# A change to a kernel

A Trainium2 kernel in Tile. Each change is traced through the code before it is run; then its result is given, and at the end why.

## The inputs

From the reference program:

~~~python
D_MODEL = 1024
BATCH = 1
SEQ = 256
DEPTH = 1
DA_HEADS = 8
DA_HEAD_DIM = 64
DA_V_DIM = 2 * DA_HEAD_DIM
DA_QK_W = DA_HEADS * 2 * DA_HEAD_DIM
DA_V_W = DA_HEADS * DA_V_DIM
Q_BLOCK = 128
DIL_PAIRS = ((128, 1), (512, 4), (2048, 16))
DIL_HEADS_PER_GROUP = 4
DIL_HEADS = DIL_HEADS_PER_GROUP * len(DIL_PAIRS)
DIL_HEAD_DIM = 64
DIL_W = DIL_HEADS * DIL_HEAD_DIM
DIL_OUT_W = DIL_HEADS_PER_GROUP * DIL_HEAD_DIM
N_BRANCH = 2
IN_COLS = 2 * DA_QK_W + DA_V_W + 3 * DIL_W + N_BRANCH * D_MODEL
ROPE_THETA = 500000.0
ROT_DIM = 16
D_FF = 2816
EPS = 1e-6
NEG = -1e30
N_META = 16
D_HY = 512
HY_GROUPS = 8
HY_SHORT = 3
HY_EMB = 33
HY_BANDS = (HY_EMB - 1) // 2
HY_FFN = 64
HY_TARGET = 1e-2
HY_DECAY_HI = 0.3
HY_DECAY_LO = 1.5
D_RG = 1024
RG_HEADS = 8
RG_HEAD_DIM = D_RG // RG_HEADS
RG_CONV = 4
RG_C = 8.0
PEER_HEADS = 8
N_KEYS = 128
N_EXPERTS = N_KEYS * N_KEYS
D_KEY = 256
D_HALF = D_KEY // 2
PEER_TOPK = 16
PEER_CHUNK = 16
D_IN = 3 * D_HY + 2 * D_RG + 2 * D_MODEL
def setup_inputs(seed=0):
    out = dict(first_inputs(seed))
    for name, value in second_inputs(seed + 1).items():
        if name != "x":
            out[name + "_2"] = value
    return out
def setup_inputs(seed=0):
    import zlib
    import numpy as np
    out = dict(_drawn_inputs(seed))
    spreads = {}
    factors = {'g_final_2': 8.287,
     'g_mix_2': 2.815,
     'b_gate_2': 7.675,
     'hy_conv_b_2': 2.895,
     'hy_b1_2': 2.889,
     'hy_freq_2': 8.0,
     'rg_gate_b_2': 27.47,
     'g_ffn_2': 30.728,
     'rg_conv_b_2': 6.03}
    for name, (base, spread) in spreads.items():
        noise = np.random.default_rng([zlib.crc32(name.encode()), seed]).standard_normal(out[name].shape)
        drawn = base * np.exp(spread * noise) if base else spread * noise
        out[name] = __import__('jax').numpy.asarray(drawn.astype(out[name].dtype))
    for name, factor in factors.items():
        out[name] = (out[name] * factor).astype(out[name].dtype)
    return out
~~~

## The kernel

This version passes the check below. Parts that the changes do not touch are left out, as marked.

~~~python
import math
from contextlib import ExitStack
from itertools import chain
import numpy as np
import concourse.bass as bass
from concourse import mybir
from concourse._compat import with_exitstack
F32 = mybir.dt.float32
F32R = mybir.dt.float32r
BF16 = mybir.dt.bfloat16
I32 = mybir.dt.int32
U32 = mybir.dt.uint32
AF = mybir.ActivationFunctionType
ALU = mybir.AluOpType
AX = mybir.AxisListType
PSUM = bass.MemoryType.PSUM
D = 1024
T = 256
META = 16
L = T + META
NFF = 22
EPS = 1e-6
NEG = -1e30
THETA = 500000.0
LAG = 6
HALVES = (slice(0, 512), slice(512, 1024))
FREE_ACC, FREE_MM = ("tr", "tr", "acc", "acc"), ("tr", "tr", "mm", "mm")
DA_SCALE = 0.125
LAM_INIT = 0.8 - 0.6 * math.exp(-0.3 * 0)
TC = ((0, 91), (91, 91), (182, 90))
NF = L + 1
FC = 91
RAW, NH, NL, AHEAD = 3, 4, 4, 4
MAGIC = 12582912.0
INV2PI = float(np.float32(1.0 / (2.0 * math.pi)))
TWO_PI = 2.0 * math.pi
PI_A = float(np.float32(6.28125))
PI_B = float(np.float32(TWO_PI - 6.28125))
PI_C = float(np.float32(TWO_PI - 6.28125 - float(np.float32(TWO_PI - 6.28125))))
PRE1, PREM, PRE2, MIX, FFN = range(5)
POST1, POSTM, POST2, FINAL = range(4)
def _col_blocks(w, nk, per):
    k, c = w.shape
    a = w.reshape(nk, 128, c // (128 * per), per, 128).transpose(2, 1, 3, 0, 4)
    return a.reshape(-1, 128, 1024)
def _row_blocks(w):
    return w.reshape(-1, 128, 1024)
def _ffn_stream(w_gu, w_down):
    gu = _col_blocks(w_gu, 8, 1)
    dn = _row_blocks(w_down)
    out = []
    for j in range(NFF):
        out += [gu[j], gu[NFF + j]]
        if j:
            out.append(dn[j - 1])
    out.append(dn[NFF - 1])
    return out
GATES_A = 2
MIX_ORDER = [(0, 0), (0, 1), (0, 2), (1, 0), (1, 1), (1, 2)]
# ... lines 60 to 94 left out
COLS = {}
def _columns(a):
    parts = []
    n = 0
    def put(name, x):
        nonlocal n
        COLS[name] = n
        n += x.shape[1]
        parts.append(x.astype(np.float32, copy=False))
    def chan(x):
        return np.ascontiguousarray(x.reshape(-1, 128).T)
    def pad(x):
        return np.concatenate([x, np.zeros((128 - x.shape[0], x.shape[1]), np.float32)], axis=0)
# ... lines 108 to 127 left out
def _constants():
# ... lines 129 to 142 left out
    for win, dil in ((128, 1), (512, 4), (2048, 16)):
        ok = ((q - k) % dil == 0) & (np.abs(q - k) <= win // 2)
        masks.append(np.where(ok, 0.0, NEG))
    mk = np.stack(masks).reshape(3, 2, 128, T).transpose(2, 0, 1, 3)
    c["masks"] = np.ascontiguousarray(mk).astype(ml_dtypes.bfloat16)
# ... lines 148 to 176 left out
def host_layout(a):
# ... lines 178 to 188 left out
    d["skip"] = a["hy_skip_2"]
    d["gate_w"] = np.ascontiguousarray(a["rg_gate_w_2"][0].reshape(32, 128, 128).transpose(1, 0, 2))
    d["keys"] = np.ascontiguousarray(a["peer_keys_2"][0].reshape(16, 128, 128).transpose(2, 0, 1))
    d.update(_constants())
    return d
class Stream:
    def __init__(self, nc, pool, srcs):
        self.nc, self.pool = nc, pool
        self.src = [s[i] for s in srcs for i in range(s.shape[0])]
        self.raw, self.out = {}, {}
        self.loaded = self.done = self.used = 0
        self.pool_every = 0
    def load_to(self, n):
        while self.loaded < min(n, len(self.src)):
            t = self.pool.tile([128, 1024], F32, tag="raw", name="raw", bufs=RAW)
            self.nc.sync.dma_start(t, self.src[self.loaded])
            self.raw[self.loaded] = t
            self.loaded += 1
    def split_to(self, n):
        nc = self.nc
        while self.done < min(n, len(self.src)):
# ... lines 210 to 212 left out
            h = self.pool.tile([128, 1024], F32R, tag="wh", name="wh", bufs=NH)
            lo = self.pool.tile([128, 1024], F32R, tag="wl", name="wl", bufs=NL)
            nc.scalar.copy(h, raw)
            eng = nc.gpsimd if self.pool_every and i % self.pool_every == 0 else nc.vector
            eng.tensor_tensor(lo, raw, h.bitcast(F32), op=ALU.subtract)
            self.out[i] = (h, lo)
            self.done += 1
            self.load_to(i + 1 + RAW)
    def next(self, ahead=AHEAD):
        i = self.used
        self.used += 1
        self.split_to(i + ahead)
        return self.out.pop(i)
class Pump:
    def __init__(self):
        self.active = []
    def add(self, gen):
        self.active.append(gen)
    def step(self):
        for g in list(self.active):
            try:
                next(g)
            except StopIteration:
                self.active.remove(g)
    def drain(self):
        while self.active:
            self.step()
@with_exitstack
def body(ctx, tc, a, o, upto=99):
    nc = tc.nc
    ctx.enter_context(tc.manual_schedule())
    P0 = ctx.enter_context(tc.tile_pool(name="p0", bufs=1))
    PS = ctx.enter_context(tc.tile_pool(name="ps", bufs=1, space=PSUM))
    ws = Stream(nc, P0, [a["ws"], a["us"], a["vs"]])
    pump = Pump()
    def psum(tag):
        return PS.tile([128, 512], F32, tag=tag, name=tag, bufs={"mm": 2, "acc": 3, "od": 1, "tr": 2}[tag])
    def accs():
        return [psum("acc"), psum("acc"), psum("acc"), psum("od")]
    def cols(name, i=0, n=1):
        k = COLS[name] + i
        return col_t[:, k:k + n]
    def mm3(out, lh, ll, rh, rl, start, stop):
        nc.tensor.matmul(out, lh, rh, start=start, stop=False)
        nc.tensor.matmul(out, lh, rl, start=False, stop=False)
        nc.tensor.matmul(out, ll, rh, start=False, stop=stop)
    def gemm_w(out, w, xs, nk=8, base=0):
        h, lo = w
        for n in range(nk):
            sl = slice((base + n) * 128, (base + n + 1) * 128)
            mm3(out, h[:, sl], lo[:, sl], xs[0][n], xs[1][n], n == 0, n == nk - 1)
    def gemm_rows(acc, w, xh, xl, start, stop):
        h, lo = w
        for tt in range(2):
            ts_ = slice(tt * 128, tt * 128 + 128)
            for hf in range(2):
                cs = slice(hf * 512, hf * 512 + 512)
                mm3(acc[2 * tt + hf], xh[:, ts_], xl[:, ts_], h[:, cs], lo[:, cs], start, stop)
    def split(h, lo, src, eng=None):
        nc.scalar.copy(h, src)
        (eng or nc.vector).tensor_tensor(lo, src, h.bitcast(F32), op=ALU.subtract)
    xctx = ctx.enter_context(ExitStack())
    PX = xctx.enter_context(tc.tile_pool(name="px", bufs=1))
    ident = P0.tile([128, 128], F32, name="ident")
    col_t = P0.tile([128, a["cols"].shape[1]], F32, name="col_t")
    nhalf = P0.tile([128, 16], F32, name="nhalf")
    hT = P0.tile([128, 8, L], F32R, tag="hT", name="hT")
    lT = P0.tile([128, 8, L], F32R, tag="lT", name="lT")
    x = PX.tile([128, 2, D], F32, name="x")
# ... lines 282 to 287 left out
    def gain(i, pool):
        g = pool.tile([128, D], F32, tag="gain", name="gain", bufs=1)
        nc.gpsimd.dma_start(g, a["gains"][i:i + 1, :].to_broadcast([128, D]))
        return g
    xs_all = ([hT[:, k, :] for k in range(8)], [lT[:, k, :] for k in range(8)])
    xs_x = ([hT[:, k, META:L] for k in range(8)], [lT[:, k, META:L] for k in range(8)])
    def inv_root(r, s, eps):
        p, n = r.shape
        nc.gpsimd.tensor_scalar(r, s, eps, None, op0=ALU.add)
        nc.gpsimd.tensor_tensor(r, r, nhalf[:p, :n], op=ALU.pow)
    def row_sum(pool, src, p=128):
        sq = pool.tile([128, D], F32, tag="junk", name="junk", bufs=1)
        r = pool.tile([128, 1], F32, tag="rstd", name="rstd", bufs=4)
        nc.scalar.activation(sq[:p], src, AF.Square, scale=1.0 / 32.0, accum_out=r[:p])
        return r[:p]
    def finish(acc, ops):
        for n, i in ((0, 0), (0, 1), (0, 2), (1, 0), (1, 1), (0, 3), (1, 2), (1, 3)):
            (h, lo), xh, xl = ops[n]
            ts_, cs = slice(i // 2 * 128, i // 2 * 128 + 128), slice(i % 2 * 512, i % 2 * 512 + 512)
            mm3(acc[i], xh[:, ts_], xl[:, ts_], h[:, cs], lo[:, cs], False, n == 1)
    def half_sums(pool, src, factor=1.0, junk=None):
        sq = pool.tile([128, D], F32, tag="junk", name="junk", bufs=1) if junk is None else junk
        ss = pool.tile([128, 2], F32, tag="ssq2", name="ssq2", bufs=2)
        for hf, sl in enumerate(HALVES):
            nc.scalar.activation(sq[:, sl], src(sl), AF.Square, scale=1.0 / (32.0 * factor), accum_out=ss[:, hf:hf + 1])
        return ss
    def rstd(pool, ss, factor=1.0):
        r = pool.tile([128, 1], F32, tag="rstd", name="rstd", bufs=4)
        nc.gpsimd.tensor_scalar(r, ss[:, 0:1], ss[:, 1:2], EPS / (factor * factor), op0=ALU.add, op1=ALU.add)
        nc.gpsimd.tensor_tensor(r, r, nhalf[:, :1], op=ALU.pow)
        return r
    def residual(pool, acc, g, factor):
# ... lines 320 to 325 left out
        for tt in range(2):
            ss.append(half_sums(pool, lambda sl: acc[2 * tt + sl.start // 512], factor))
            ys.append(pool.tile([128, D], F32, tag="xn", name="xn", bufs=2))
        for tt in range(2):
# ... lines 330 to 334 left out
    def norm_x(pool, gi, tags, early=lambda: None):
        ss = [half_sums(pool, lambda sl: x[:, tt, sl]) for tt in range(2)]
        pts = [psum(t) for t in tags]
        for tt in range(2):
            r = rstd(pool, ss[tt])
            y = pool.tile([128, D], F32, tag="xn", name="xn", bufs=2)
# ... lines 341 to 349 left out
    def evac_norm(src, k, gi, c0, n):
        h, lo = hT[:, k, c0:c0 + n], lT[:, k, c0:c0 + n]
        g = cols("g_pre", gi * 8 + k)
        nc.scalar.activation(h, src, AF.Copy, scale=g)
        nc.vector.scalar_tensor_tensor(lo, src, g, h.bitcast(F32), op0=ALU.mult, op1=ALU.subtract)
    def norm_meta(pool, gi):
        meta = pool.tile([META, D], F32, name="meta")
# ... lines 357 to 371 left out
    def ffn(pool, gpost, gi, tags):
        acc = accs()
        hs = {}
        def down(j):
            ah, al = hs.pop(j)
            gemm_rows(acc, ws.next(), ah, al, j == 0, j == NFF - 1)
        for j in range(NFF):
# ... lines 379 to 381 left out
            s = pool.tile([128, T], F32, tag="silu", name="silu", bufs=2)
            nc.scalar.activation(s, pt[:, :T], AF.Silu)
            av = pool.tile([128, T], F32, tag="av", name="av", bufs=2)
            nc.vector.tensor_tensor(av, s, pt[:, T:], op=ALU.mult)
            ah = pool.tile([128, T], F32R, tag="ah", name="ah", bufs=3)
            al = pool.tile([128, T], F32R, tag="al", name="al", bufs=3)
# ... lines 388 to 396 left out
    def dump():
        for tt in range(2):
            nc.sync.dma_start(o[tt * 128:(tt + 1) * 128, :], x[:, tt, :])
    def range_reduce(pool, out, arg, shift, shape):
        k = pool.tile(shape, F32, tag="rr_k", name="rr_k", bufs=1)
        nc.vector.tensor_scalar(k, arg, INV2PI, shift / TWO_PI, op0=ALU.mult, op1=ALU.add)
        nc.vector.tensor_scalar(k, k, MAGIC, None, op0=ALU.add)
        nc.vector.tensor_scalar(k, k, -MAGIC, None, op0=ALU.add)
        nc.vector.scalar_tensor_tensor(out, k, -PI_A, arg, op0=ALU.mult, op1=ALU.add)
        nc.vector.scalar_tensor_tensor(out, k, -PI_B, out, op0=ALU.mult, op1=ALU.add)
        nc.vector.scalar_tensor_tensor(out, k, -PI_C, out, op0=ALU.mult, op1=ALU.add)
        if shift:
            nc.vector.tensor_scalar(out, out, shift, None, op0=ALU.add)
        nc.vector.tensor_scalar(out, out, 3.1415925, -3.1415925, op0=ALU.min, op1=ALU.max)
    mctx = ctx.enter_context(ExitStack())
    MC = mctx.enter_context(tc.tile_pool(name="mc", bufs=1))
    swapm = MC.tile([128, 128], F32, name="swapm")
    identb = MC.tile([128, 128], BF16, name="identb")
    masks = MC.tile([128, 3, 2, T], BF16, name="masks")
    posi = MC.tile([128, T], I32, name="posi")
    ropeC = MC.tile([128, T], F32, name="ropeC")
    ropeS = MC.tile([128, T], F32, name="ropeS")
    ones = MC.tile([64, 128], F32, name="ones")
    lprod = MC.tile([64, 2], F32, name="lprod")
    lexp = MC.tile([128, 2], F32, name="lexp")
    nlam = MC.tile([128, 1], F32, name="nlam")
    def mixer_tables(FP):
# ... lines 424 to 427 left out
        ang = FP.tile([128, T], F32, name="ang")
# ... lines 429 to 448 left out
    def first_splits():
        ws.pool_every = 2
        ws.split_to(2)
        ws.pool_every = 0
    with tc.tile_pool(name="ffn1", bufs=1) as FP:
# ... lines 454 to 458 left out
    with tc.tile_pool(name="mix", bufs=1) as MP:
        va = MP.tile([128, 2, D], F32, tag="va", name="va")
        ov = MP.tile([128, 2, 8, 128], F32, name="ov")
        oaH = MP.tile([128, 8, T], F32R, name="oaH")
        oaL = MP.tile([128, 8, T], F32R, name="oaL")
        vz = MP.tile([128, 2, 12, 128], F32, name="vz")
        kdiag = [MP.tile([128, 2, T], F32, name=f"kdiag{i}") for i in range(3)]
# ... lines 466 to 469 left out
        acc = accs()
        for k in range(8):
            gemm_rows(acc, ws.next(), hT[:, k, META:L], lT[:, k, META:L], k == 0, k == 7)
        for tt in range(2):
            for hf in range(2):
                sl = slice(hf * 512, hf * 512 + 512)
                if hf:
                    nc.scalar.copy(va[:, tt, sl], acc[2 * tt + hf])
                else:
                    nc.vector.tensor_copy(va[:, tt, sl], acc[2 * tt + hf])
        def qk_block(tag):
            pt = psum("mm")
            gemm_w(pt[:, :T], ws.next(), xs_x)
            t = MP.tile([128, T], F32, tag=tag, name=tag, bufs=2)
            nc.scalar.copy(t, pt[:, :T])
            return t
        def rope_pair(qs, ks, res):
# ... lines 487 to 493 left out
            m2 = MP.tile([128, 2, T], F32, tag="m2", name="m2", bufs=1)
            nc.vector.tensor_tensor(m2, sw.rearrange("p (a t) -> p a t", a=2),
                                    ropeS[:, None, :].to_broadcast([128, 2, T]), op=ALU.mult)
            qr = MP.tile([128, T], F32, tag="qr", name="qr", bufs=2)
# ... lines 498 to 500 left out
            for c in range(2):
                ps_ = slice(c * 64, c * 64 + 64)
                nc.vector.tensor_tensor(kd[ps_, c, :], ks[ps_], m2[ps_, 1], op=ALU.add)
            res.append((qr, kd))
            yield
        def scores(qr, kd, mask):
            out = []
            for qt in range(2):
                sc = psum("acc")
                if mask is not None:
                    nc.tensor.matmul(sc, identb, masks[:, mask, qt][:, None, :].to_broadcast([128, 2, T]),
                                     start=True, stop=False)
                nc.tensor.matmul(sc, qr[:, qt * 128:qt * 128 + 128], kd.rearrange("p a t -> p (a t)"),
                                 start=mask is None, stop=True)
                out.append(sc.rearrange("p (a t) -> p a t", a=2))
            return out
        def exps(sc, e, mx, nb, ls):
            for qt in range(2):
                nc.vector.tensor_reduce(mx[:, qt, :], sc[qt], axis=AX.X, op=ALU.max)
                nc.vector.tensor_scalar(nb[:, qt, :], mx[:, qt, :], -DA_SCALE, None, op0=ALU.mult)
                for c in range(2):
                    nc.scalar.activation(e[:, qt, c, :], sc[qt][:, c, :], AF.Exp, bias=nb[:, qt, c:c + 1],
                                         scale=DA_SCALE, accum_out=ls[:, qt, c:c + 1])
        def transpose4(src):
            pt = psum("tr")
            v = pt.rearrange("p (k q) -> p k q", k=2)
            for qt in range(2):
                for kc in range(2):
                    nc.tensor.transpose(v[:, kc, qt * 128:qt * 128 + 128],
                                        src[:, qt, kc * 128:kc * 128 + 128], ident)
            return v
        def diff_head(h, qs, ks):
# ... lines 533 to 537 left out
            e = MP.tile([128, 2, 2, T], F32, tag="e", name="e", bufs=2)
            mx = MP.tile([128, 2, 2], F32, tag="mx", name="mx", bufs=2)
            nb = MP.tile([128, 2, 2], F32, tag="nb", name="nb", bufs=2)
            ls = MP.tile([128, 2, 2], F32, tag="ls", name="ls", bufs=2)
# ... lines 542 to 552 left out
            aT = MP.tile([128, 2, T], F32, tag="aT", name="aT", bufs=2)
# ... lines 554 to 561 left out
            nc.vector.tensor_copy(ov[:, :, h, :], pv[:, :T].rearrange("p (q e) -> p q e", q=2))
            heads_done.append(h)
        heads_done = []
        lock = []
        def subln():
            while len(heads_done) < 8:
                yield
            sq = MP.tile([128, 2, 8, 128], F32, tag="big", name="sq", bufs=1)
            ss = MP.tile([128, 2, 8], F32, name="ss")
# ... lines 571 to 580 left out
            for c in range(4):
                sl = (slice(None), c // 2, slice(4 * (c % 2), 4 * (c % 2) + 4))
                nc.gpsimd.tensor_tensor(ov[sl], ov[sl], ss[sl][:, :, None].to_broadcast([128, 4, 128]), op=ALU.mult)
                yield
            while lock[:1] != [0]:
                yield
            for i in range(4):
# ... lines 588 to 606 left out
        odH = MP.tile([128, 2, T], F32R, name="odH")
        odL = MP.tile([128, 2, T], F32R, name="odL")
        dl = {}
        def dil_scores(s, g, qs, ks):
# ... lines 611 to 616 left out
            if g == 0:
                dl[s] = (MP.tile([128, 3, 2, 2, T], F32, tag="big2", name="ed", bufs=1),
                         MP.tile([128, 3, 2, 2], F32, tag="mxd", name="mxd", bufs=2),
                         MP.tile([128, 3, 2, 2], F32, tag="nbd", name="nbd", bufs=2),
                         MP.tile([128, 3, 2, 2], F32, tag="lsd", name="lsd", bufs=2))
# ... lines 622 to 626 left out
            m = MP.tile([128, 2, 2], F32, tag="md", name="md", bufs=2)
# ... lines 628 to 636 left out
            for gg in range(3):
                for c in range(2):
                    for qt in range(2):
                        eng = nc.vector if qt else nc.gpsimd
                        eng.tensor_scalar(e[:, gg, qt, c, :], e[:, gg, qt, c, :], mx[:, gg, qt, c:c + 1],
                                          None, op0=ALU.mult)
                yield
            yield
            while s and lock[:1] != [2]:
                yield
            od = psum("od")
            vs, es = {}, {}
            for n in range(8):
                if 1 <= n <= 6:
                    es[n - 1] = MP.tile([128, 2, T], F32, tag="eT", name="eT", bufs=2)
# ... lines 652 to 664 left out
        def gate_blocks(c0, c1):
            if not sg:
                sg.extend(MP.tile([128, 8, T], F32, tag=t, name=f"sg_{t}") for t in ("va", "big"))
            for c in range(c0, c1):
                for i in range(2):
                    pt = psum("mm")
                    gemm_w(pt[:, :T], ws.next(), xs_x)
                    if i:
                        nc.scalar.copy(sg[i][:, c, :], pt[:, :T])
                    else:
                        nc.vector.tensor_copy(sg[i][:, c, :], pt[:, :T])
                    pump.step()
# ... lines 677 to 699 left out
                        nc.scalar.copy(dst[:, :, :, c, c * 64:c * 64 + 64], pv[:, :, :, c, :])
                gate_blocks(0, GATES_A)
        gate_blocks(GATES_A, 8)
        nc.scalar.activation(sg[0], sg[0], AF.Sigmoid)
        nc.scalar.activation(sg[1], sg[1], AF.Sigmoid)
        oxs = ([oaH[:, k, :] for k in range(8)], [oaL[:, k, :] for k in range(8)])
        dxs = ([odH[:, k, :] for k in range(2)], [odL[:, k, :] for k in range(2)])
        ws.pool_every = 2
        for c in range(8):
            pt = psum("mm")
            gemm_w(pt[:, :T], ws.next(), oxs)
            nc.vector.tensor_tensor(sg[0][:, c, :], pt[:, :T], sg[0][:, c, :], op=ALU.mult)
            pump.step()
        pump.drain()
        ws.pool_every = 0
        merged = []
        def merge_out():
            c, m = merged.pop(0)
            split(hT[:, c:c + 2, META:L], lT[:, c:c + 2, META:L], m)
        for b in range(4):
            if b % 2 == 0:
                w = ws.next()
            pt = psum("acc")
            for j in range(2):
                gemm_w(pt[:, j * T:j * T + T], w, dxs, nk=2, base=2 * (2 * (b % 2) + j))
            c = 2 * b
            m = MP.tile([128, 2, T], F32, tag="xn", name="mg", bufs=2)
            nc.vector.tensor_tensor(m, pt.rearrange("p (a t) -> p a t", a=2), sg[1][:, c:c + 2, :], op=ALU.mult)
            nc.gpsimd.tensor_tensor(m, m, sg[0][:, c:c + 2, :], op=ALU.add)
            merged.append((c, m))
            if b:
                merge_out()
        merge_out()
        acc = accs()
        g = gain(POSTM, MP)
        for k in range(6):
            gemm_rows(acc, ws.next(), hT[:, k, META:L], lT[:, k, META:L], k == 0, False)
        finish(acc, [(ws.next(AHEAD - n), hT[:, k, META:L], lT[:, k, META:L]) for n, k in enumerate((6, 7))])
        residual(MP, acc, g, 1.0)
        norm_x(MP, PRE2, FREE_ACC)
    mctx.close()
    if upto == 2:
        return dump()
    hctx = ctx.enter_context(ExitStack())
    PH = hctx.enter_context(tc.tile_pool(name="ph", bufs=1))
    dft = PH.tile([91, 2, 3, NF], F32, name="dft")
    idft = PH.tile([91, 2, 3, T], F32, name="idft")
    spec = PH.tile([91, 2, 3, 512], F32, name="spec")
    nc.gpsimd.dma_start(dft, a["dft"])
    nc.gpsimd.dma_start(idft, a["idft"])
    cdec = PH.tile([128, 16], F32, name="cdec")
    ncd = PH.tile([128, 16], F32, name="ncd")
    def rg_decay():
        lam = cols("rg_lam", 0, 16)
        nc.vector.tensor_scalar(cdec, lam, -1.0, None, op0=ALU.mult)
        nc.vector.tensor_tensor(cdec, cdec, lam, op=ALU.min)
        nc.scalar.activation(cdec, cdec, AF.Exp)
        yield
        nc.vector.tensor_scalar(cdec, cdec, 1.0, None, op0=ALU.add)
        nc.scalar.activation(cdec, cdec, AF.Ln)
        yield
        nc.vector.tensor_scalar(ncd, lam, -1.0, 0.0, op0=ALU.mult, op1=ALU.max)
        nc.vector.tensor_tensor(cdec, cdec, ncd, op=ALU.add)
        nc.vector.tensor_scalar(ncd, cdec, -8.0, None, op0=ALU.mult)
        nc.vector.tensor_scalar(cdec, cdec, 8.0, None, op0=ALU.mult)
    def filt(HP):
        decay = HP.tile([91, 3, 512], F32, name="decay")
        zT = HP.tile([33, L], F32, name="zT")
        w1 = HP.tile([33, 64], F32, name="w1")
        w2 = HP.tile([64, 64], F32, name="w2")
        w3 = HP.tile([65, 1024], F32, name="w3")
        skip = HP.tile([1, 512], F32, name="skip")
        for t, n in ((decay, "decay"), (zT, "zT"), (w1, "hy_w1"), (w2, "hy_w2"), (w3, "hy_w3"), (skip, "skip")):
            nc.gpsimd.dma_start(t, a[n])
        hd = HP.tile([65, L], F32, name="hd")
        hr = HP.tile([64, L], F32, name="hr")
        nc.gpsimd.memset(hd, 1.0)
        yield
        for n, (w, src) in enumerate(((w1, zT), (w2, hd[:64]))):
            pt = psum("tr")
            nc.tensor.matmul(pt[:64, :L], w, src, start=True, stop=True)
            yield
            nc.vector.tensor_scalar(hr, pt[:64, :L], cols("mlp", 2 * n)[:64], cols("mlp", 2 * n + 1)[:64],
                                    op0=ALU.add, op1=ALU.mult)
            ha = HP.tile([64, L], F32, tag="ha", name="ha", bufs=1)
            range_reduce(HP, ha, hr, 0.0, [64, L])
            nc.scalar.activation(hd[:64], ha, AF.Sin)
            yield
        ks = HP.tile([91, 3, 512], F32, name="ks")
        kd = HP.tile([91, 3, 512], F32, name="kd")
        kf = HP.tile([91, 512], F32, name="kf")
        kb = HP.tile([91, 512], F32, name="kb")
        for i, (t0, n) in enumerate(TC):
            pts = []
            for j in range(2):
                pt = psum("tr")
                nc.tensor.matmul(pt[:n], hd[:, t0:t0 + n], w3[:, j * 512:j * 512 + 512], start=True, stop=True)
                pts.append(pt)
            yield
            nc.vector.tensor_tensor(kf[:n], pts[0][:n], decay[:n, i], op=ALU.mult)
            nc.vector.tensor_tensor(kb[:n], pts[1][:n], decay[:n, i], op=ALU.mult)
            if i == 0:
                nc.vector.tensor_copy(kb[0:1], skip)
            nc.gpsimd.tensor_tensor(ks[:n, i], kf[:n], kb[:n], op=ALU.add)
            nc.gpsimd.tensor_tensor(kd[:n, i], kb[:n], kf[:n], op=ALU.subtract)
            yield
        for part, src in ((0, ks), (1, kd)):
            for f in range(3):
                pt = psum("tr")
                for i, (t0, n) in enumerate(TC):
                    nc.tensor.matmul(pt[:FC], dft[:n, part, i, f * FC:(f + 1) * FC], src[:n, i],
                                     start=i == 0, stop=i == 2)
                yield
                nc.scalar.copy(spec[:, part, f], pt[:FC])
                yield
    with tc.tile_pool(name="ffn2", bufs=1) as FP:
        pump.add(chain(rg_decay(), norm_meta(FP, MIX), filt(FP)))
        ffn(FP, gain(POST2, FP), MIX, FREE_ACC)
    if upto == 3:
        return dump()
    with tc.tile_pool(name="b2", bufs=1) as BP:
        rxp = BP.tile([128, 8, L + 6], F32, tag="rxp", name="rxp")
        nc.gpsimd.memset(rxp, 0.0)
        xc = [BP.tile([128, 8, L], F32, name=f"xc{d}") for d in range(2)]
        rr = BP.tile([128, 8, L], F32, tag="rr", name="rr")
        ii = BP.tile([128, 8, L], F32, tag="ii", name="ii")
        aa = BP.tile([128, 8, L], F32, name="aa")
        got = {"rx": 0, "conv": 0, "hy": 0}
        def rg_taps(b, first):
            for d in range(2):
                out = xc[d][:, b, :]
                for j in ((0,) if first else (1, 2, 3)):
                    off = 3 - j if d == 0 else 3 + j
                    src = rxp[:, b, off:off + L]
                    w = cols("rg_w", (d * 4 + j) * 8 + b)
                    if first:
                        nc.gpsimd.tensor_scalar(out, src, w, cols("rg_b", d * 8 + b), op0=ALU.mult, op1=ALU.add)
                    else:
                        nc.vector.scalar_tensor_tensor(out, src, w, out, op0=ALU.mult, op1=ALU.add)
        def rg_conv():
            for b in range(9):
                while got["rx"] <= min(b, 7):
                    yield
                if b:
                    rg_taps(b - 1, False)
                    got["conv"] = b
                if b < 8:
                    rg_taps(b, True)
                yield
        def gate_load(d):
            gate_w = BP.tile([128, 16, 128], F32, tag="gate_w", name="gate_w")
            nc.scalar.dma_start(gate_w, a["gate_w"][:, d * 16:d * 16 + 16, :])
            return gate_w
        def rg_gates(d, gate_w, per):
            for b0 in range(0, 8, per):
                while got["conv"] < min(b0 + per + 1, 8):
                    yield
                pts = {}
                for b in range(b0, b0 + per):
                    for g in range(2):
                        pts[b, g] = psum("od" if b % 2 and g else "acc")
                        nc.tensor.matmul(pts[b, g][:, :L], gate_w[:, g * 8 + b, :], xc[d][:, b, :],
                                         start=True, stop=True)
                yield
                for b in range(b0, b0 + per):
                    for g, dst in ((0, rr), (1, ii)):
                        nc.scalar.activation(dst[:, b, :], pts[b, g][:, :L], AF.Sigmoid,
                                             bias=cols("gate_b", (d * 2 + g) * 8 + b))
        def rg_scan(d):
            first = 0 if d == 0 else L - 1
            for b in range(8):
                nc.scalar.activation(aa[:, b, :], rr[:, b, :], AF.Exp, scale=ncd[:, d * 8 + b:d * 8 + b + 1])
                nc.scalar.activation(rr[:, b, :], rr[:, b, :], AF.Tanh, scale=cdec[:, d * 8 + b:d * 8 + b + 1])
                nc.gpsimd.tensor_tensor(xc[d][:, b, :], xc[d][:, b, :], ii[:, b, :], op=ALU.mult)
                nc.gpsimd.tensor_tensor(ii[:, b, :], aa[:, b, :], aa[:, b, :], op=ALU.mult)
                if b % 2:
                    yield
                    for c in (b - 1, b):
                        nc.vector.scalar_tensor_tensor(rr[:, c, :], ii[:, c, :], 1.0, rr[:, c, :], op0=ALU.add,
                                                       op1=ALU.mult)
            nc.scalar.activation(rr, rr, AF.Sqrt)
            nc.gpsimd.memset(rr[:, :, first:first + 1], 1.0)
            yield
            for b in range(8):
                nc.vector.tensor_tensor(rr[:, b, :], rr[:, b, :], xc[d][:, b, :], op=ALU.mult)
                if d == 0:
                    nc.vector.tensor_tensor_scan(xc[d][:, b, :], aa[:, b, :], rr[:, b, :], 0.0,
                                                 op0=ALU.mult, op1=ALU.add)
                else:
                    nc.vector.tensor_tensor_scan(xc[d][:, b, ::-1], aa[:, b, ::-1], rr[:, b, ::-1], 0.0,
                                                 op0=ALU.mult, op1=ALU.add)
                    nc.gpsimd.tensor_tensor(xc[0][:, b, META:], xc[0][:, b, META:], xc[1][:, b, META:],
                                            op=ALU.add)
                if b % 2:
                    yield
        def rg_chain():
            gw = gate_load(0)
            yield from rg_gates(0, gw, 1)
            gw = gate_load(1)
            yield from rg_scan(0)
            yield from rg_gates(1, gw, 2)
            yield from rg_scan(1)
        def rg_end(rgg, yrH, yrL):
            nc.scalar.activation(rgg, rgg, AF.Gelu_apprx_tanh)
            for b in range(8):
                nc.vector.tensor_tensor(rgg[:, b, :], rgg[:, b, :], xc[0][:, b, META:], op=ALU.mult)
                split(yrH[:, b, :], yrL[:, b, :], rgg[:, b, :])
        ws.pool_every = 2
        pump.add(rg_conv())
        pump.add(rg_chain())
        for b in range(8):
            pt = psum("mm")
            gemm_w(pt[:, :L], ws.next(), xs_all)
            nc.scalar.copy(rxp[:, b, 3:3 + L], pt[:, :L])
            pump.step()
            got["rx"] = b + 1
        hyp = BP.tile([128, L + 2], F32, name="hyp0"), BP.tile([128, L + 2], F32, name="hyp1")
        for t in hyp:
            nc.gpsimd.memset(t, 0.0)
        hu = BP.tile([128, 12, L], F32, tag="hu", name="hu")
        vt = BP.tile([91, 3, 512], F32, name="vt")
        for n in range(12):
            blk = 4 + n if n < 8 else n - 8
            pt = psum("mm")
            gemm_w(pt[:, :L], ws.next(), xs_all)
            t = hyp[n % 2]
            nc.scalar.copy(t[:, 1:1 + L], pt[:, :L])
            out = hu[:, n, :]
            for j in range(3):
                w = cols("hy_w", j * 12 + blk)
                if j == 0:
                    nc.vector.tensor_scalar(out, t[:, 0:L], w, cols("hy_b", blk), op0=ALU.mult, op1=ALU.add)
                else:
                    nc.vector.scalar_tensor_tensor(out, t[:, j:j + L], w, out, op0=ALU.mult, op1=ALU.add)
            if 4 <= n < 8:
                nc.gpsimd.tensor_tensor(out, out, hu[:, n - 4, :], op=ALU.mult)
            pump.step()
        hyH = BP.tile([128, 4, T], F32R, tag="meta", name="hyH")
        hyL = BP.tile([128, 4, T], F32R, tag="gain", name="hyL")
        def hyena():
            for i, (t0, n) in enumerate(TC):
                pt = psum("tr")
                for c in range(4):
                    nc.tensor.transpose(pt[:n, c * 128:c * 128 + 128], hu[:, 4 + c, t0:t0 + n], ident)
                yield
                nc.scalar.copy(vt[:n, i], pt[:n])
            yield
            for f in range(3):
                pts = []
                for part in range(2):
                    pt = psum("tr")
                    for i, (t0, n) in enumerate(TC):
                        nc.tensor.matmul(pt[:FC], dft[:n, part, i, f * FC:(f + 1) * FC], vt[:n, i],
                                         start=i == 0, stop=i == 2)
                    pts.append(pt)
                yield
                us = BP.tile([91, 2, 512], F32, tag="junk", name="us", bufs=1)
                tmp = BP.tile([91, 2, 512], F32, tag="xn", name="tmp", bufs=2)
                nc.scalar.copy(us[:, 0], pts[0][:FC])
                nc.scalar.copy(us[:, 1], pts[1][:FC])
                kc, kd = spec[:, 0, f], spec[:, 1, f]
                nc.gpsimd.tensor_tensor(tmp[:, 0], us[:, 1], kd, op=ALU.mult)
                nc.vector.tensor_tensor(tmp[:, 1], us[:, 1], kc, op=ALU.mult)
                nc.vector.tensor_tensor(kc, us[:, 0], kc, op=ALU.mult)
                nc.gpsimd.tensor_tensor(kd, us[:, 0], kd, op=ALU.mult)
                nc.vector.tensor_tensor(kc, kc, tmp[:, 0], op=ALU.add)
                nc.vector.tensor_tensor(kd, kd, tmp[:, 1], op=ALU.subtract)
                yield
            for c in range(4):
                pt = psum("tr")
                for n in range(6):
                    part, f = divmod(n, 3)
                    nc.tensor.matmul(pt[:, :T], spec[:, part, f, c * 128:c * 128 + 128], idft[:, part, f],
                                     start=n == 0, stop=n == 5)
                yield
                nc.vector.tensor_tensor(hu[:, c, :T], pt[:, :T], hu[:, 8 + c, META:], op=ALU.mult)
                split(hyH[:, c, :], hyL[:, c, :], hu[:, c, :T])
                got["hy"] = c + 1
                yield
        pump.add(hyena())
        rgg = BP.tile([128, 8, T], F32, tag="rxp", name="rgg")
        for b in range(8):
            pt = psum("mm")
            gemm_w(pt[:, :T], ws.next(), xs_x)
            nc.scalar.copy(rgg[:, b, :], pt[:, :T])
            pump.step()
        glg = [BP.tile([128, 8, T], F32, tag=t, name=f"glg_{t}") for t in ("gate_w", "glg")]
        for b in range(16):
            pt = psum("mm")
            gemm_w(pt[:, :T], ws.next(), xs_x)
            nc.scalar.copy(glg[b // 8][:, b % 8, :], pt[:, :T])
            pump.step()
        while got["hy"] < 4:
            pump.step()
        for b in range(8):
            nc.scalar.activation(glg[0][:, b, :], glg[0][:, b, :], AF.Sigmoid, bias=cols("b_gate", b))
        hxs = ([hyH[:, k, :] for k in range(4)], [hyL[:, k, :] for k in range(4)])
        th = BP.tile([128, 8, T], F32, tag="hu", name="th")
        for i in range(4):
            pt = psum("mm")
            w = ws.next()
            for j in range(2):
                gemm_w(pt[:, j * T:j * T + T], w, hxs, nk=4, base=4 * j)
            nc.vector.tensor_tensor(th[:, 2 * i:2 * i + 2, :], pt.rearrange("p (a t) -> p a t", a=2),
                                    glg[0][:, 2 * i:2 * i + 2, :], op=ALU.mult)
            pump.step()
            pump.step()
        pump.drain()
        yrH = BP.tile([128, 8, T], F32R, tag="rr", name="yrH")
        yrL = BP.tile([128, 8, T], F32R, tag="ii", name="yrL")
        rg_end(rgg, yrH, yrL)
        for b in range(8):
            nc.scalar.activation(glg[1][:, b, :], glg[1][:, b, :], AF.Sigmoid, bias=cols("b_gate", 8 + b))
        rxs = ([yrH[:, k, :] for k in range(8)], [yrL[:, k, :] for k in range(8)])
        for c in range(8):
            pt = psum("mm")
            gemm_w(pt[:, :T], ws.next(), rxs)
            m = BP.tile([128, T], F32, tag="mg", name="mg", bufs=2)
            nc.vector.tensor_tensor(m, pt[:, :T], glg[1][:, c, :], op=ALU.mult)
            nc.gpsimd.tensor_tensor(m, m, th[:, c, :], op=ALU.add)
            split(hT[:, c, META:L], lT[:, c, META:L], m)
        ws.pool_every = 0
        acc = accs()
        for k in range(6):
            gemm_rows(acc, ws.next(), hT[:, k, META:L], lT[:, k, META:L], k == 0, False)
        finish(acc, [(ws.next(AHEAD - n), hT[:, k, META:L], lT[:, k, META:L]) for n, k in enumerate((6, 7))])
        residual(BP, acc, None, 1.0)
        norm_x(BP, FFN, FREE_ACC)
    hctx.close()
    if upto == 4:
        return dump()
    res = nc.dram_tensor("res", (T, D), F32, kind="Internal").ap()
    for tt in range(2):
        nc.sync.dma_start(res[tt * 128:(tt + 1) * 128, :], x[:, tt, :])
    xctx.close()
    PP = ctx.enter_context(tc.tile_pool(name="peer", bufs=1))
    DP = ctx.enter_context(tc.tile_pool(name="dp", bufs=1, space=bass.MemoryType.DRAM))
    iota = PP.tile([128, 128], F32, name="iota")
    nc.gpsimd.dma_start(iota, a["iota"])
    eT = [PP.tile([128, 3, 128], F32, name=f"eT{tt}") for tt in range(2)]
    stored = [DP.tile([128, 8 if i < 15 else 4, T], F32, name=f"act{i}") for i in range(16)]
    def experts_in(i, between=pump.step):
        pt = psum("mm")
        gemm_w(pt[:, :T], ws.next(), xs_x)
        between()
        gemm_w(pt[:, T:], ws.next(), xs_x)
        st = PP.tile([128, 2, T], F32, tag="st", name="st", bufs=2)
        last[i] = st
        nc.scalar.activation(st, pt.rearrange("p (e t) -> p e t", e=2), AF.Gelu_apprx_tanh)
        if i < 62:
            nc.scalar.dma_start(stored[i // 4][:, 2 * (i % 4):2 * (i % 4) + 2, :], st)
    last = {}
    n_in = [0]
    with tc.tile_pool(name="route", bufs=1) as RP:
        keys = RP.tile([128, 16, 128], F32, name="keys")
        nc.gpsimd.dma_start(keys, a["keys"])
        v = RP.tile([128, 2, 16, 16], F32, name="v")
        vi = RP.tile([128, 2, 16, 16], U32, name="vi")
        def top16(val, idx, src, n):
            scr = RP.tile([128, 256], F32, tag="scr", name="scr", bufs=1)
            nc.vector.max(val[:, 0:8], src)
            nc.vector.max_index(idx[:, 0:8], val[:, 0:8], src)
            nc.vector.match_replace(scr[:, :n], val[:, 0:8], src, -3.0e38)
            nc.vector.max(val[:, 8:16], scr[:, :n])
            nc.vector.max_index(idx[:, 8:16], val[:, 8:16], scr[:, :n])
        def key_scores(b, qb):
            pt = psum("acc")
            for tt in range(2):
                nc.tensor.matmul(pt[:, tt * 128:tt * 128 + 128], qb[:, tt * 128:tt * 128 + 128], keys[:, b, :],
                                 start=True, stop=True)
            yield
            for tt in range(2):
                top16(v[:, tt, b], vi[:, tt, b], pt[:, tt * 128:tt * 128 + 128], 128)
        ws.pool_every = 2
        for b in range(16):
            pt = psum("mm")
            gemm_w(pt[:, :T], ws.next(), xs_x)
            qb = RP.tile([128, T], F32, tag="qb", name="qb", bufs=2)
            nc.scalar.copy(qb, pt[:, :T])
            pump.step()
            pump.add(key_scores(b, qb))
        def route(tt):
            B4 = [128, 8, 16, 16]
            vf = RP.tile([128, 16, 16], F32, tag="vf", name="vf", bufs=1)
            nc.vector.tensor_copy(vf, vi[:, tt])
            cand = RP.tile([128, 8, 256], F32, tag="cand", name="cand")
            vv = v[:, tt].rearrange("p (h two) k -> p h two k", two=2)
            fv = vf.rearrange("p (h two) k -> p h two k", two=2)
            nc.gpsimd.tensor_tensor(cand.rearrange("p h (i j) -> p h i j", i=16),
                                    vv[:, :, 0, :, None].to_broadcast(B4),
                                    vv[:, :, 1, None, :].to_broadcast(B4), op=ALU.add)
            cs = RP.tile([128, 8, 16], F32, tag="cs", name="cs", bufs=1)
            ci = RP.tile([128, 8, 16], U32, tag="ci", name="ci", bufs=1)
            yield
            yield
            for h in range(8):
                top16(cs[:, h], ci[:, h], cand[:, h], 256)
                yield
            ee = RP.tile([128, 3, 8, 16], F32, tag="ee", name="ee", bufs=1)
            ex = RP.tile([128, 8, 16], F32, tag="ex", name="ex", bufs=1)
            nc.vector.tensor_tensor(ex, cs, cs[:, :, 0:1].to_broadcast([128, 8, 16]), op=ALU.subtract)
            nc.scalar.activation(ex, ex, AF.Exp)
            pos = RP.tile([128, 2, 8, 16], F32, tag="pos", name="pos", bufs=1)
            cf = RP.tile([128, 8, 16], F32, tag="cf", name="cf", bufs=1)
            nc.vector.tensor_copy(cf, ci)
            nc.vector.tensor_scalar(pos[:, 0], cf, 1.0 / 16.0, -7.5 / 16.0, op0=ALU.mult, op1=ALU.add)
            nc.vector.tensor_scalar(pos[:, 0], pos[:, 0], MAGIC, None, op0=ALU.add)
            nc.vector.tensor_scalar(pos[:, 0], pos[:, 0], -MAGIC, None, op0=ALU.add)
            nc.vector.scalar_tensor_tensor(pos[:, 1], pos[:, 0], -16.0, cf, op0=ALU.mult, op1=ALU.add)
            sm = RP.tile([128, 8], F32, tag="sm", name="sm", bufs=1)
            nc.vector.tensor_reduce(sm, ex, axis=AX.X, op=ALU.add)
            nc.vector.reciprocal(sm, sm)
            nc.vector.tensor_tensor(ee[:, 2], ex, sm[:, :, None].to_broadcast([128, 8, 16]), op=ALU.mult)
            yield
            for p in range(2):
                oh = RP.tile([128, 8, 16, 16], F32, tag="oh", name="oh")
                nc.vector.tensor_tensor(oh, pos[:, p, :, :, None].to_broadcast(B4),
                                        iota[:, None, None, :16].to_broadcast(B4), op=ALU.is_equal)
                yield
                nc.gpsimd.tensor_tensor(oh, oh, fv[:, :, p, None, :].to_broadcast(B4), op=ALU.mult)
                yield
                yield
                nc.vector.tensor_reduce(ee[:, p], oh, axis=AX.X, op=ALU.add)
                yield
            pt = psum("tr")
            for n in range(3):
                nc.tensor.transpose(pt[:, n * 128:n * 128 + 128], ee[:, n].rearrange("p h k -> p (h k)"), ident)
            yield
            nc.scalar.copy(eT[tt], pt[:, :384].rearrange("p (n t) -> p n t", n=3))
        def route_all():
            yield
            for tt in range(2):
                yield from route(tt)
        pump.add(route_all())
        while pump.active:
            experts_in(n_in[0])
            n_in[0] += 1
            pump.step()
        ws.pool_every = 0
    with tc.tile_pool(name="dense", bufs=1) as GP:
        gd = GP.tile([128, 128, T], F32, name="gd")
        iotab = GP.tile([128, 128], BF16, name="iotab")
        nc.gpsimd.tensor_copy(iotab, iota)
        wp = GP.tile([128, 2, 128], F32, name="wp")
        def weight_parts(w):
            b = GP.tile([128, 128], BF16, tag="ow", name="wb", bufs=8)
            for src, rest in ((w, wp[:, 0]), (wp[:, 0], wp[:, 1])):
                nc.vector.tensor_copy(b, src)
                nc.vector.tensor_tensor(rest, src, b, op=ALU.subtract)
                nc.vector.tensor_copy(src, b)
        def weights_dense():
            ohs = {}
            for t in range(T + LAG):
                if t < T:
# ... lines 1154 to 1156 left out
                    oh = GP.tile([128, 4, 128], BF16, tag="ow", name="oh2", bufs=8)
# ... lines 1158 to 1179 left out
        def paced(i):
            for _ in range(min(i + 1, busy) * total // busy - min(i, busy) * total // busy):
                pump.step()
        sv = {}
        def fetch(b):
            if b < 16:
                sv[b] = P0.tile([128, 8, T], F32, tag="lT" if b % 2 else "hT", name="sv")
                nc.gpsimd.dma_start(sv[b][:, :8 if b < 15 else 4, :], stored[b])
        order = list(range(124, 128)) + list(range(124))
        def act_split(n):
            e = order[n]
            src = last[e // 2] if e >= 124 else sv[e // 8][:, e % 8 - e % 2:e % 8 - e % 2 + 2, :]
            if e % 2 == 0:
                nc.gpsimd.tensor_tensor(src, src, gd[:, e:e + 2, :], op=ALU.mult)
            ah = GP.tile([128, T], F32R, tag="ow", name="ah", bufs=8)
            al = GP.tile([128, T], F32R, tag="ow", name="al", bufs=8)
            split(ah, al, src[:, e % 2])
            if e % 8 == 7 and e < 120:
                fetch(e // 8 + 2)
            return ah, al
# ... lines 1200 to 1208 left out
        acc = accs()
        for n in range(126):
            nxt.append(act_split(n + 2))
            ah, al = nxt.pop(0)
            gemm_rows(acc, ws.next(), ah, al, n == 0, False)
        gf = P0.tile([128, D], F32, tag="raw", name="gf", bufs=RAW)
        nc.scalar.dma_start(gf, a["gains"][FINAL:FINAL + 1, :].to_broadcast([128, D]))
        x2 = [P0.tile([128, D], F32, tag="raw", name="x2", bufs=RAW) for tt in range(2)]
# ... lines 1217 to 1222 left out
        jk = P0.tile([128, D], F32, tag="wh", name="jk", bufs=NH)
        ss = [half_sums(GP, lambda sl: x2[tt][:, sl], junk=jk) for tt in range(2)]
        for tt in range(2):
            r = rstd(GP, ss[tt])
            for hf, sl in enumerate(HALVES):
                nc.vector.scalar_tensor_tensor(x2[tt][:, sl], x2[tt][:, sl], r, gf[:, sl], op0=ALU.mult, op1=ALU.mult)
                eng = nc.scalar if hf else nc.sync
                eng.dma_start(o[tt * 128:(tt + 1) * 128, sl], x2[tt][:, sl])
def kernel(**inputs):
# ... lines 1232 to 1237 left out
    for name, v in data.items():
        arrays[f"in_{name}_dram"] = v
        args[name] = nc.dram_tensor(f"in_{name}_dram", v.shape, mybir.dt.from_np(v.dtype), kind="ExternalInput").ap()
    out = nc.dram_tensor("out_0_dram", (T, D), F32, kind="ExternalOutput").ap()
# ... lines 1242 to 1246 left out
~~~

## The check

Each version is built for the chip and then run in the instruction-level simulator with its race detector on. The run must end, and the outputs must be finite and agree with the reference within bounds. A version can fail by a data race, a semaphore race, a deadlock, NaN or inf, wrong values, a read of memory that it has not written, or a refusal by the build. The simulator fills memory that was never written with NaN and refuses most reads of bytes that still belong to an earlier tile. Tile gives a tile its slot at its first write; tiles of one tag take their slots in the order in which the code first writes them, while other ready work may be reordered; a deadlock over slots is found when the kernel is built.

## Change 1, to the kernel above

~~~diff
--- before.py
+++ after.py
@@ -852,7 +852,7 @@
             return gate_w
         def rg_gates(d, gate_w, per):
             for b0 in range(0, 8, per):
-                while got["conv"] < min(b0 + per + 1, 8):
+                while got["conv"] < min(b0 + per + 2, 8):
                     yield
                 pts = {}
                 for b in range(b0, b0 + per):
@@ -871,12 +871,9 @@
                 nc.scalar.activation(aa[:, b, :], rr[:, b, :], AF.Exp, scale=ncd[:, d * 8 + b:d * 8 + b + 1])
                 nc.scalar.activation(rr[:, b, :], rr[:, b, :], AF.Tanh, scale=cdec[:, d * 8 + b:d * 8 + b + 1])
                 nc.gpsimd.tensor_tensor(xc[d][:, b, :], xc[d][:, b, :], ii[:, b, :], op=ALU.mult)
-                nc.gpsimd.tensor_tensor(ii[:, b, :], aa[:, b, :], aa[:, b, :], op=ALU.mult)
-                if b % 2:
-                    yield
-                    for c in (b - 1, b):
-                        nc.vector.scalar_tensor_tensor(rr[:, c, :], ii[:, c, :], 1.0, rr[:, c, :], op0=ALU.add,
-                                                       op1=ALU.mult)
+                yield
+                nc.vector.tensor_tensor(ii[:, b, :], aa[:, b, :], aa[:, b, :], op=ALU.mult)
+                nc.vector.scalar_tensor_tensor(rr[:, b, :], ii[:, b, :], 1.0, rr[:, b, :], op0=ALU.add, op1=ALU.mult)
             nc.scalar.activation(rr, rr, AF.Sqrt)
             nc.gpsimd.memset(rr[:, :, first:first + 1], 1.0)
             yield
@@ -983,8 +980,10 @@
             gemm_w(pt[:, :T], ws.next(), xs_x)
             nc.scalar.copy(rgg[:, b, :], pt[:, :T])
             pump.step()
-        glg = [BP.tile([128, 8, T], F32, tag=t, name=f"glg_{t}") for t in ("gate_w", "glg")]
+        glg = []
         for b in range(16):
+            if b % 8 == 0:
+                glg.append(BP.tile([128, 8, T], F32, tag="gate_w" if b else "glg", name=f"glg{b // 8}"))
             pt = psum("mm")
             gemm_w(pt[:, :T], ws.next(), xs_x)
             nc.scalar.copy(glg[b // 8][:, b % 8, :], pt[:, :T])
~~~

### Trace

1. The diff, hunk by hunk.
 - `rg_gates`: the Python wait on `got["conv"]` goes from `min(b0 + per + 1, 8)` to `min(b0 + per + 2, 8)`. It shifts when the gate matmuls (PSUM tags "acc" and "od", reads of `gate_w` and `xc`) are emitted.
 - `rg_scan`: the square `ii = aa * aa` moves from GpSimd to VectorE. The `rr` update becomes per block instead of per pair. There is now a `yield` for every `b`, so eight in place of four.
 - `glg`: the two tiles are created at b = 0 and b = 8, with tags exchanged. `glg[0]` takes "glg" and `glg[1]` takes "gate_w".

2. Pump timing under the new wait. Can the condition stay false for ever? The rx loop makes steps 1 to 8, and at step s `got["rx"]` is s-1. `rg_conv` is added first, so it runs first in each step.
 - Step 1 only yields, and step 2 runs `rg_taps(0, True)`.
 - Step 3 finishes block 0, so conv = 1. In general conv = s-2.
 - Step 9 has rx = 8 and gives conv = 7. Step 10 is b = 8, where `min(b, 7)` is 7, and conv = 8.

 The cap in `min(..., 8)` is therefore met at step 10. For `per = 1`, b0 = 0 needs 3 and fires at step 5. Then b0 = 1 needs 4 at step 6, b0 = 4 needs 7 at step 9, b0 = 5 needs 8 at step 10, b0 = 6 falls at step 11 and b0 = 7 at step 12. No wait is unreachable.

3. Does a gate matmul read an `xc` block whose taps are unfinished? conv = n means that `rg_taps(n - 1, False)` has been emitted, so blocks 0 to n-1 are complete in both directions. Block b0 needs conv of at least b0 + 1, and gets b0 + 3 or 8. The wait has only become stricter, so this closes.

4. PSUM slots in `rg_gates`. With per = 1, an even b takes two "acc" tiles, and an odd b takes one "acc" and one "od". After the `yield` the sigmoids for b are emitted before the next b0's matmuls, so at most two tiles are held. With per = 2 the order is acc, acc, acc, od, which is exactly three "acc" and one "od". Those readers also come before the next group. Nothing in the diff alters this, and a later start adds no holder: the main loop uses "mm" and the hyena uses "tr".

5. Chain timing through the longer scan.
 - Step 13: sigmoids of block 7, then `gate_load(1)`, then scan(0) with b = 0 up to its `yield`.
 - Block b yields at step 13 + b, so b = 7 yields at step 20.
 - Step 21: tail of b = 7, the `Sqrt`, the `memset`, then `yield`.
 - Steps 22 to 25: the second loop, two blocks each.
 - Step 26: `rg_gates(1, gw, 2)` with b0 = 0. Steps 27, 28 and 29 take b0 = 2, 4 and 6.
 - Step 30: the last sigmoids and the start of scan(1).

 So the second `gate_w` tile is first written by the DMA of step 13 and last read by matmuls emitted at step 29.

6. The "gate_w" slot has one buffer, since its pool has `bufs=1`. Does `glg[1]` claim it while matmuls that need the second `gate_w` are still to be emitted? Main-loop steps: rx 1 to 8, the twelve `hu` blocks 9 to 20, the eight `rgg` blocks 21 to 28, and the sixteen `glg` blocks 29 to 44. The copy at `glg` index b comes before step 29 + b. `glg[1]` is first written at b = 8, between steps 36 and 37. The last gate matmul is from step 29, so seven whole steps separate them.
 With the former tag order, "gate_w" would be written before step 29, ahead of the b0 = 6 matmuls. The ScalarE copy would then stand in front of work it depends on. The third hunk removes that case.
 Order within the tag is gate_load(0), gate_load(1), `glg[1]`, as the code writes them. The wait for the slot at step 13 is on matmuls emitted by step 12, whose PSUM slots were freed by earlier sigmoids. No cycle forms.

7. Sizes and names. `gate_w` is 16 × 128 × 4 = 8192 bytes per partition, and a `glg` tile is 8 × 256 × 4 = 8192. Both tags keep their maximum, so space does not grow. `glg[b // 8]` at b = 0 finds one entry and at b = 8 finds two. All later reads, the sigmoids with `cols("b_gate", b)` and `cols("b_gate", 8 + b)`, `th` and the final `m`, come after the loop. Every block index 0 to 7 of each tile is written.

8. Scan arithmetic, trip b = 0. `Exp` writes `aa[0]` and `Tanh` overwrites `rr[0]`. GpSimd multiplies `xc` by `ii[0]`. After the `yield` VectorE writes `ii[0] = aa*aa` and then `rr[0] = (ii + 1) * rr`. Is `ii[0]` overwritten before the GpSimd product reads it? The product is earlier in program order, so Tile records a write-after-read across the two engines and generates the semaphore. The next VectorE instruction reads the `ii` just written. The Trainium skill's VectorE page says that the DRAIN does not make such a same-engine read safe without a semaphore; here too Tile tracks the read-after-write and places the wait, since neither is in a critical section.
 Block 7's update is emitted at step 21, before the `Sqrt` on all of `rr`. Blocks 0 to 6 were done at steps 14 to 20. No block is missed, and the identity 1 - a² = tanh(·)(1 + a²) is unchanged.

9. What runs in the new gaps? During steps 13 to 21 `rg_conv` has finished (it stops at step 11). The main loop writes `hu`, `hyp` and, before step 21, `rgg` in the tag "rxp". The last `rxp` read was at step 10, so that slot is free to pass on. `hyena` starts at step 21 and touches `vt`, `spec`, `us`, `tmp`, `hu`, `hyH` and `hyL`, and reads `ident`, `dft` and `idft`. None of these touches `rr`, `ii`, `aa` or `xc`. The direction 1 sigmoids into `rr` and `ii` start at step 27, after scan(0) has emitted its last `rr` read by step 25.

10. Operand legality. `nc.vector.tensor_tensor(ii, aa, aa)` is fp32 SBUF on 128 partitions, and both inputs start at partition 0. The VectorE hang in the Trainium skill needs two SBUF inputs in different start quadrants, which is not met. `scalar_tensor_tensor` on a `[128, L]` slice with immediate 1.0 has the same form as before. No new PSUM access arises.

11. The end. Scan(1) runs blocks at steps 30 to 37, `Sqrt` at step 38, the second loop at 39 to 42, and the generator stops at 43. `hyena` reaches `got["hy"] = 4` at step 38, so the `while` falls through after step 44. Tag "hu" passes to `th` afterwards, and "rr" and "ii" pass to `yrH` and `yrL` after `pump.drain()`. `rg_end` reads a complete `xc[0]`.

12. Weighing. No fault was found. The riskiest new access is the first write of `glg[1]` into the "gate_w" slot. It is closed by `tag="gate_w" if b else "glg"`, which moves that write after step 36, against the last gate matmul at step 29. The forecast is a pass.

Verdict before the run: it passes the check (chance of passing: 95 in 100).

### Result

The version passed the check.

## Why change 1 passed

A near version deadlocked:

~~~text
DeadlockException: Deadlock detected!
Tile acc_8715 (needed by I-8716, InstMatmult from kernel.py::861) is waiting for a slot of tag 'acc' (without tag= or offset=, a tile's tag is its name) of pool 'ps' (bufs=3); all of that tag's slots are held by acc_8659, acc_8661, acc_8663.
Tile glg_gate_w_8677 (needed by I-8710, InstTensorCopy from kernel.py::987) is waiting for a slot of tag 'gate_w' of pool 'b2' (bufs=1); all of that tag's slots are held by gate_w_8024.
[cut]
~~~

From that version to this one:

~~~diff
--- before.py
+++ after.py
@@ -981,6 +981,8 @@
             nc.scalar.copy(rgg[:, b, :], pt[:, :T])
             pump.step()
-        glg = [BP.tile([128, 8, T], F32, tag=t, name=f"glg_{t}") for t in ("gate_w", "glg")]
+        glg = []
         for b in range(16):
+            if b % 8 == 0:
+                glg.append(BP.tile([128, 8, T], F32, tag="gate_w" if b else "glg", name=f"glg{b // 8}"))
             pt = psum("mm")
             gemm_w(pt[:, :T], ws.next(), xs_x)
~~~

The riskiest place is the one-buffer tag "gate_w". Counting `pump.step()` calls, hunks 1 and 2 move the last direction 1 gate matmuls from step 24 to step 29: one step from the stricter wait, four from the eight `yield`s in `rg_scan`. The `glg` loop makes steps 29 to 44, so its first copy comes before step 29.

The near version gave that first tile the tag "gate_w". Its message shows `glg_gate_w_8677` waiting for the slot of `gate_w_8024`, and matmul I-8716 waiting for an "acc" slot. The three holders `acc_8659`, `acc_8661` and `acc_8663` are likely the group of b0 = 4 from step 28, whose sigmoids are emitted at step 29, behind the blocked ScalarE copy I-8710. The message is cut, so that last link comes from the code: the copy waits for matmuls that wait for sigmoids behind the copy.

The passing version writes `tag="gate_w" if b else "glg"`, so the slot changes hands only at b = 8, after step 36, when every gate matmul has been emitted. The deciding rule is from the code and the message: under `tc.manual_schedule()`, a one-buffer slot must not be claimed ahead of work on the same engine that its holder's readers depend on.

The trace in hindsight. The forecast was right. Step 6 decided it, and it also foresaw the near version's failure: "The ScalarE copy would then stand in front of work it depends on." Step 5's schedule recounts the same: second `gate_w` loaded at step 13, its last matmuls at step 29, against the `glg[1]` write after step 36. The steps 2, 4 and 11 counts hold too: conv = 8 at step 10, three "acc" and one "od", `hyena` done at 38, scan(1) ended at 43.

The result settles the doubts over slots, the moved VectorE square and the stricter wait, in build and simulator; a chip is not run.

To carry over. When a change adds yields to a pumped generator, recount at which step its last reader of a one-buffer tag is emitted, and compare that with the step at which the main loop first writes the next tile of that tag.
